# Latent key and value projections of the DSA branch moved to split float32r products, with operands placed in reused buffers

A Trainium2 kernel in raw Bass, reviewed for correctness before it was run.

## The reference

~~~python
import math
import jax
import jax.numpy as jnp
from jax import lax
import numpy as np
D_MODEL = 1024
BATCH = 1
SEQ = 256
DEPTH = 1
HEAD_DIM = 64
A_HEADS = 8
B_HEADS = 8
N_SELF_HEADS = A_HEADS + B_HEADS
W_A = A_HEADS * HEAD_DIM
W_B = B_HEADS * HEAD_DIM
MOBA_BLOCK = 256
MOBA_TOPK = 3
MOBA_Q_CHUNK = 64
Q_BLOCK = 128
DSA_KV_RANK = 256
IDX_HEADS = 8
IDX_DIM = 32
DSA_TOPK = 256
REL_BUCKETS = 32
REL_MAX_DIST = 128
X_HEADS = 4
W_X = X_HEADS * HEAD_DIM
MEM_LEN = 256
N_GROUPS = 4
EXPERTS_PER_GROUP = 8
N_EXPERTS = N_GROUPS * EXPERTS_PER_GROUP
EXPERT_TOPK = 2
D_EXPERT = 512
MOE_BLOCK = 256
EPS = 1e-6
NEG = -1e30
OFF_AQ = 0
OFF_AK = OFF_AQ + W_A
OFF_AV = OFF_AK + W_A
OFF_BQ = OFF_AV + W_A
OFF_CKV = OFF_BQ + W_B
OFF_IQ = OFF_CKV + DSA_KV_RANK
OFF_IK = OFF_IQ + IDX_HEADS * IDX_DIM
OFF_IW = OFF_IK + IDX_DIM
OFF_GA = OFF_IW + IDX_HEADS
OFF_GB = OFF_GA + D_MODEL
IN_COLS = OFF_GB + D_MODEL
kernel_name = 'hybrid_moba_dsa_hmoe_block'
def rms_norm(x, g):
    xf = x.astype(jnp.float32)
    y = xf * lax.rsqrt(jnp.mean(xf * xf, axis=-1, keepdims=True) + EPS)
    return (y * g.astype(jnp.float32)).astype(x.dtype)
def t5_bucket(dist):
    n = jnp.maximum(dist, 0)
    max_exact = REL_BUCKETS // 2
    nf = jnp.maximum(n, 1).astype(jnp.float32)
    large = max_exact + (jnp.log(nf / max_exact) / math.log(REL_MAX_DIST / max_exact)
                         * (REL_BUCKETS - max_exact)).astype(jnp.int32)
    large = jnp.minimum(large, REL_BUCKETS - 1)
    return jnp.where(n < max_exact, n, large)
def moba_attention(q, k, v, bias_tab):
    Bn, T, H, Dh = q.shape
    nkb = -(-T // MOBA_BLOCK)
    tp = nkb * MOBA_BLOCK
    pad = ((0, 0), (0, tp - T), (0, 0), (0, 0))
    kb = jnp.pad(k, pad).reshape(Bn, nkb, MOBA_BLOCK, H, Dh).transpose(0, 3, 1, 2, 4)
    vb = jnp.pad(v, pad).reshape(Bn, nkb, MOBA_BLOCK, H, Dh).transpose(0, 3, 1, 2, 4)
    kmean = jnp.mean(kb, axis=3)
    tk = min(MOBA_TOPK, nkb)
    scale = Dh ** -0.5
    bidx = jnp.arange(Bn)[:, None, None, None]
    hidx = jnp.arange(H)[None, None, :, None]
    hidx5 = jnp.arange(H)[None, None, :, None, None]
    inblk = jnp.arange(MOBA_BLOCK)
    blk_ids = jnp.arange(nkb)
    def chunk(i):
        q0 = i * MOBA_Q_CHUNK
        qb = lax.dynamic_slice_in_dim(q, q0, MOBA_Q_CHUNK, axis=1)
        tq = q0 + jnp.arange(MOBA_Q_CHUNK)
        own = q0 // MOBA_BLOCK
        gs = jnp.einsum('bchd,bhnd->bchn', qb, kmean).astype(jnp.float32)
        gs = jnp.where(blk_ids < own, gs, -jnp.inf)
        _, idx = lax.top_k(gs, tk)
        valid = idx < own
        k_sel = kb[bidx, hidx, idx]
        v_sel = vb[bidx, hidx, idx]
        pos = idx[..., None] * MOBA_BLOCK + inblk
        b_sel = bias_tab[hidx5, t5_bucket(tq[None, :, None, None, None] - pos)]
        l_sel = jnp.einsum('bchd,bchnkd->bchnk', qb, k_sel).astype(jnp.float32) * scale + b_sel
        l_sel = jnp.where(valid[..., None], l_sel, NEG).reshape(Bn, MOBA_Q_CHUNK, H, tk * MOBA_BLOCK)
        k_own = lax.dynamic_slice_in_dim(kb, own, 1, axis=2)[:, :, 0]
        v_own = lax.dynamic_slice_in_dim(vb, own, 1, axis=2)[:, :, 0]
        dist_own = tq[:, None] - (own * MOBA_BLOCK + inblk)[None, :]
        b_own = bias_tab[:, t5_bucket(dist_own)].transpose(1, 0, 2)[None]
        l_own = jnp.einsum('bchd,bhkd->bchk', qb, k_own).astype(jnp.float32) * scale + b_own
        l_own = jnp.where((dist_own >= 0)[None, :, None, :], l_own, NEG)
        p = jax.nn.softmax(jnp.concatenate([l_sel, l_own], axis=-1), axis=-1)
        n_sel = tk * MOBA_BLOCK
        p_sel = p[..., :n_sel].reshape(Bn, MOBA_Q_CHUNK, H, tk, MOBA_BLOCK).astype(v.dtype)
        p_own = p[..., n_sel:].astype(v.dtype)
        return (jnp.einsum('bchnk,bchnkd->bchd', p_sel, v_sel)
                + jnp.einsum('bchk,bhkd->bchd', p_own, v_own))
    out = lax.map(chunk, jnp.arange(T // MOBA_Q_CHUNK))
    return out.transpose(1, 0, 2, 3, 4).reshape(Bn, T, H, Dh)
def dsa_attention(q, k, v, q_idx, k_idx, w_idx, bias_tab):
    Bn, T, H, Dh = q.shape
    ksel = min(DSA_TOPK, T // 4)
    scale = Dh ** -0.5
    bidx = jnp.arange(Bn)[:, None, None]
    spos = jnp.arange(T)
    def chunk(i):
        q0 = i * Q_BLOCK
        qb = lax.dynamic_slice_in_dim(q, q0, Q_BLOCK, axis=1)
        qi = lax.dynamic_slice_in_dim(q_idx, q0, Q_BLOCK, axis=1)
        wi = lax.dynamic_slice_in_dim(w_idx, q0, Q_BLOCK, axis=1)
        tq = q0 + jnp.arange(Q_BLOCK)
        s = jax.nn.relu(jnp.einsum('bchd,bsd->bchs', qi, k_idx).astype(jnp.float32))
        s = jnp.einsum('bchs,bch->bcs', s, wi.astype(jnp.float32))
        s = jnp.where((spos[None, :] <= tq[:, None])[None], s, -jnp.inf)
        _, idx = lax.top_k(s, ksel)
        dist = tq[None, :, None] - idx
        k_g = k[bidx, idx]
        v_g = v[bidx, idx]
        bias = jnp.moveaxis(bias_tab[:, t5_bucket(dist)], 0, 2)
        l = jnp.einsum('bchd,bckhd->bchk', qb, k_g).astype(jnp.float32) * scale + bias
        l = jnp.where((dist >= 0)[:, :, None, :], l, NEG)
        p = jax.nn.softmax(l, axis=-1).astype(v.dtype)
        return jnp.einsum('bchk,bckhd->bchd', p, v_g)
    out = lax.map(chunk, jnp.arange(T // Q_BLOCK))
    return out.transpose(1, 0, 2, 3, 4).reshape(Bn, T, H, Dh)
def memory_cross_attention(h, m, wq, wk, wv, wo):
    Bn, T, _ = h.shape
    q = (h @ wq).reshape(Bn, T, X_HEADS, HEAD_DIM)
    km = (m @ wk).reshape(Bn, -1, X_HEADS, HEAD_DIM)
    vm = (m @ wv).reshape(Bn, -1, X_HEADS, HEAD_DIM)
    l = jnp.einsum('bthd,bmhd->bhtm', q, km).astype(jnp.float32) * HEAD_DIM ** -0.5
    p = jax.nn.softmax(l, axis=-1).astype(vm.dtype)
    o = jnp.einsum('bhtm,bmhd->bthd', p, vm).reshape(Bn, T, W_X)
    return o @ wo
def hier_moe(h, w_group, b_group, w_router, b_router, w1, w3, w2):
    Bn, T, D = h.shape
    N = Bn * T
    hf = h.reshape(N, D)
    g_logits = (hf @ w_group + b_group).astype(jnp.float32)
    g_prob = jax.nn.softmax(g_logits, axis=-1)
    g_sel = jnp.argmax(g_logits, axis=-1)
    g_w = jnp.take_along_axis(g_prob, g_sel[:, None], axis=1)
    e_logits = (hf @ w_router + b_router).astype(jnp.float32).reshape(N, N_GROUPS, EXPERTS_PER_GROUP)
    within = jnp.take_along_axis(e_logits, g_sel[:, None, None], axis=1)[:, 0]
    top_v, top_i = lax.top_k(within, EXPERT_TOPK)
    top_p = jax.nn.softmax(top_v, axis=-1)
    weight = g_w * top_p
    eid = g_sel[:, None] * EXPERTS_PER_GROUP + top_i
    A = N * EXPERT_TOPK
    e_flat = eid.reshape(A)
    tok = jnp.repeat(jnp.arange(N, dtype=jnp.int32), EXPERT_TOPK)
    w_flat = weight.reshape(A)
    counts = jax.ops.segment_sum(jnp.ones((A,), jnp.int32), e_flat, num_segments=N_EXPERTS)
    padded = ((counts + MOE_BLOCK - 1) // MOE_BLOCK) * MOE_BLOCK
    seg_end = jnp.cumsum(padded)
    seg_start = seg_end - padded
    first = jnp.cumsum(counts) - counts
    order = jnp.argsort(e_flat, stable=True)
    e_s = e_flat[order]
    dest = seg_start[e_s] + (jnp.arange(A) - first[e_s])
    R = A + N_EXPERTS * MOE_BLOCK
    NB = R // MOE_BLOCK
    row_tok = jnp.full((R,), N, jnp.int32).at[dest].set(tok[order])
    row_w = jnp.zeros((R,), jnp.float32).at[dest].set(w_flat[order])
    hpad = jnp.concatenate([hf, jnp.zeros((1, D), hf.dtype)], axis=0)
    xr = hpad[row_tok].reshape(NB, MOE_BLOCK, D)
    blk_e = jnp.minimum(jnp.searchsorted(seg_end, jnp.arange(NB) * MOE_BLOCK, side='right'),
                        N_EXPERTS - 1)
    def expert_block(args):
        xb, e = args
        return (jax.nn.silu(xb @ w1[e]) * (xb @ w3[e])) @ w2[e]
    yr = lax.map(expert_block, (xr, blk_e)).reshape(R, D)
    out = jnp.zeros((N + 1, D), jnp.float32).at[row_tok].add(yr.astype(jnp.float32) * row_w[:, None])
    return out[:N].astype(h.dtype).reshape(Bn, T, D)
def setup_inputs(seed: int = 0) -> dict:
    key = jax.random.key(seed)
    ks = jax.random.split(key, 26)
    def nrm(k, shape, scale):
        return jax.random.normal(k, shape, jnp.float32) * scale
    def gain(k, shape):
        return 1.0 + 0.02 * jax.random.normal(k, shape, jnp.float32)
    L = DEPTH
    return {
        'x': nrm(ks[0], (BATCH, SEQ, D_MODEL), 1.0),
        'mem': nrm(ks[1], (BATCH, MEM_LEN, D_MODEL), 1.0),
        'rel_bias': nrm(ks[2], (REL_BUCKETS, N_SELF_HEADS), 0.5),
        'final_norm': gain(ks[3], (D_MODEL,)),
        'norm_mix': gain(ks[4], (L, D_MODEL)),
        'w_in': nrm(ks[5], (L, D_MODEL, IN_COLS), D_MODEL ** -0.5),
        'ckv_norm': gain(ks[6], (L, DSA_KV_RANK)),
        'w_uk': nrm(ks[7], (L, DSA_KV_RANK, W_B), DSA_KV_RANK ** -0.5),
        'w_uv': nrm(ks[8], (L, DSA_KV_RANK, W_B), DSA_KV_RANK ** -0.5),
        'w_oa': nrm(ks[9], (L, W_A, D_MODEL), W_A ** -0.5),
        'w_ob': nrm(ks[10], (L, W_B, D_MODEL), W_B ** -0.5),
        'w_out': nrm(ks[11], (L, D_MODEL, D_MODEL), D_MODEL ** -0.5),
        'norm_x': gain(ks[12], (L, D_MODEL)),
        'mem_norm': gain(ks[13], (L, D_MODEL)),
        'wq_x': nrm(ks[14], (L, D_MODEL, W_X), D_MODEL ** -0.5),
        'wk_x': nrm(ks[15], (L, D_MODEL, W_X), D_MODEL ** -0.5),
        'wv_x': nrm(ks[16], (L, D_MODEL, W_X), D_MODEL ** -0.5),
        'wo_x': nrm(ks[17], (L, W_X, D_MODEL), W_X ** -0.5),
        'norm_moe': gain(ks[18], (L, D_MODEL)),
        'w_group': nrm(ks[19], (L, D_MODEL, N_GROUPS), D_MODEL ** -0.5),
        'b_group': nrm(ks[20], (L, N_GROUPS), 0.01),
        'w_router': nrm(ks[21], (L, D_MODEL, N_EXPERTS), D_MODEL ** -0.5),
        'b_router': nrm(ks[22], (L, N_EXPERTS), 0.01),
        'w1': nrm(ks[23], (L, N_EXPERTS, D_MODEL, D_EXPERT), D_MODEL ** -0.5),
        'w3': nrm(ks[24], (L, N_EXPERTS, D_MODEL, D_EXPERT), D_MODEL ** -0.5),
        'w2': nrm(ks[25], (L, N_EXPERTS, D_EXPERT, D_MODEL), D_EXPERT ** -0.5),
    }
def reference(x, mem, rel_bias, final_norm, norm_mix, w_in, ckv_norm, w_uk, w_uv, w_oa, w_ob,
              w_out, norm_x, mem_norm, wq_x, wk_x, wv_x, wo_x, norm_moe, w_group, b_group,
              w_router, b_router, w1, w3, w2):
    Bn, T, _ = x.shape
    bias_a = rel_bias[:, :A_HEADS].T
    bias_b = rel_bias[:, A_HEADS:].T
    idx_scale = (IDX_HEADS ** -0.5) * (IDX_DIM ** -0.5)
    for l in range(DEPTH):
        h = rms_norm(x, norm_mix[l])
        z = h @ w_in[l]
        qa = z[..., OFF_AQ:OFF_AK].reshape(Bn, T, A_HEADS, HEAD_DIM)
        ka = z[..., OFF_AK:OFF_AV].reshape(Bn, T, A_HEADS, HEAD_DIM)
        va = z[..., OFF_AV:OFF_BQ].reshape(Bn, T, A_HEADS, HEAD_DIM)
        oa = moba_attention(qa, ka, va, bias_a).reshape(Bn, T, W_A) @ w_oa[l]
        qb = z[..., OFF_BQ:OFF_CKV].reshape(Bn, T, B_HEADS, HEAD_DIM)
        ckv = rms_norm(z[..., OFF_CKV:OFF_IQ], ckv_norm[l])
        kb = (ckv @ w_uk[l]).reshape(Bn, T, B_HEADS, HEAD_DIM)
        vb = (ckv @ w_uv[l]).reshape(Bn, T, B_HEADS, HEAD_DIM)
        q_idx = z[..., OFF_IQ:OFF_IK].reshape(Bn, T, IDX_HEADS, IDX_DIM)
        k_idx = z[..., OFF_IK:OFF_IW]
        w_idx = z[..., OFF_IW:OFF_GA] * idx_scale
        ob = dsa_attention(qb, kb, vb, q_idx, k_idx, w_idx, bias_b).reshape(Bn, T, W_B) @ w_ob[l]
        ga = jax.nn.sigmoid(z[..., OFF_GA:OFF_GB])
        gb = jax.nn.sigmoid(z[..., OFF_GB:IN_COLS])
        x = x + (ga * oa + gb * ob) @ w_out[l]
        x = x + memory_cross_attention(rms_norm(x, norm_x[l]), rms_norm(mem, mem_norm[l]),
                                       wq_x[l], wk_x[l], wv_x[l], wo_x[l])
        x = x + hier_moe(rms_norm(x, norm_moe[l]), w_group[l], b_group[l], w_router[l],
                         b_router[l], w1[l], w3[l], w2[l])
    return rms_norm(x, final_norm)
_drawn_inputs = setup_inputs
def setup_inputs(seed=0):
    import zlib
    import numpy as np
    out = dict(_drawn_inputs(seed))
    spreads = {}
    factors = {'final_norm': 9.034,
     'ckv_norm': 4.828,
     'norm_x': 4.887,
     'mem_norm': 4.769,
     'b_group': 33.496,
     'b_router': 43.473,
     'norm_moe': 8.0}
    for name, (base, spread) in spreads.items():
        noise = np.random.default_rng([zlib.crc32(name.encode()), seed]).standard_normal(out[name].shape)
        drawn = base * np.exp(spread * noise) if base else spread * noise
        out[name] = jnp.asarray(drawn.astype(out[name].dtype))
    for name, factor in factors.items():
        out[name] = (out[name] * factor).astype(out[name].dtype)
    return out
~~~

## The kernel before

This version passed the check below.

Parts that the change does not touch are left out, as marked.

~~~python
import math
from contextlib import ExitStack
import numpy as np
import concourse.bass as bass
from concourse import mybir
ALU = mybir.AluOpType
ACT = mybir.ActivationFunctionType
AX_X = mybir.AxisListType.X
F32 = mybir.dt.float32
F32R = mybir.dt.float32r
I32 = mybir.dt.int32
BF16 = mybir.dt.bfloat16
P = 128
T, D = 256, 1024
TT = T // P
KD = D // P
HEADS, HD = 8, 64
W_HEADS = HEADS * HD
RANK = 256
IDX_HEADS, IDX_DIM = 8, 32
TOPK = min(256, T // 4)
BUCKETS, MAX_DIST = 32, 128
MEM, X_HEADS = 256, 4
W_X = X_HEADS * HD
GROUPS, PER_GROUP = 4, 8
EXPERTS = GROUPS * PER_GROUP
D_E = 512
FC = D_E // P
N_RT = GROUPS + EXPERTS
RT_ROWS = 64
EPS = 1e-6
NEG = -1e30
TAKEN = -3e38
SCALE = HD ** -0.5
C_AQ, C_AK, C_AV, C_BQ = (i * W_HEADS for i in range(4))
C_CKV = 4 * W_HEADS
C_IQ = C_CKV + RANK
C_IK = C_IQ + IDX_HEADS * IDX_DIM
C_GA = C_IK + IDX_DIM + IDX_HEADS
C_GB = C_GA + D
SLOTS = 32
SHARE = P // SLOTS
STEPS = EXPERTS // SHARE
ROUNDS = T // SLOTS
RING = 3
MOE_SLOTS = [7, 1, 2, 0, 8, 3, 9, 4, 5, 6, 10]
MOE_RING = len(MOE_SLOTS)
EXTRA_UNIT = 3
EXTRA_ASKED = 1
EARLY_HALF = {8: 0, 9: 0, 10: 0, 11: 1}
EARLY_PAIR = {4: "km", 1: "out0", 2: "out2"}
AGAIN_RING = 8
SLOT = 4096
SLICE = SLOT // SHARE
MOE_CHUNKS = 12
FIRST_GATHERS = [(6, (0,)), (7, (1,)), (2, (2, 3)), (3, (4, 5)), (6, (6, 7))]
UNROLL = 2
TURNS = STEPS // UNROLL
TURN_CHUNKS = UNROLL * MOE_CHUNKS
ALL_UNITS = STEPS * MOE_CHUNKS
K_ID, K_CAUSAL, K_SLOT = 0, P, 4 * P
K_KEPT = K_SLOT + SLOTS
K_LT, K_ONE = K_KEPT, K_KEPT + P
K_N = K_ONE + P
FAR = 1024
def shape_constants():
# ... lines 67 to 77 left out
    b = np.zeros((BUCKETS, T + P), np.float32)
    for m, n in enumerate(dist):
        if n < 0:
            continue
# ... lines 82 to 86 left out
JOBS = (["iq", "ikw", "ckv", "aq0", "aq1", "ckvT", "ak0", "ak1", "av0", "av1"]
        + [f"ga{i}" for i in range(4)]
        + ["bq0", "bq1", "kb0", "kb1", "vb0", "vb1", "gb0", "gb1", "oa0", "oa1", "gb2", "oa2", "gb3", "oa3"]
        + [f"ob{i}" for i in range(4)] + ["km"]
        + [f"out{i}" for i in range(4)] + ["qx0", "qx1", "vm", "ox0", "ox1"]
        + [f"xo{i}" for i in range(4)])
CHUNKS = ["ckv_iq", "aq", "ak", "av", "ga0", "ga1", "bq", "uk_uv", "gb0", "gb1",
          "oa", "ob", "kx_qx", "out0", "out1", "vx_ox"]
CHUNK_SLOT = [c % RING for c in range(len(CHUNKS) - 1)] + [6]
LAST_JOB = {"ckv_iq": "ckv", "aq": "aq1", "ak": "ak1", "av": "av1", "ga0": "ga1", "ga1": "ga3",
            "uk_uv": "vb1", "bq": "bq1", "gb0": "gb1", "gb1": "gb3", "oa": "oa3", "ob": "ob3", "out0": "out1",
            "out1": "out3", "kx_qx": "qx", "vx_ox": "xo3"}
PARTS = {"uk_uv": 2, "out0": 2, "out1": 2, "kx_qx": 2, "vx_ox": 2}
assert CHUNK_SLOT[-1] == MOE_SLOTS[-2]
SPLITS = (["iq", "ikw", "ckv", "aq0", "aq1", "ak0", "ak1", "av0", "av1"] + [f"ga{i}" for i in range(4)]
          + ["bq0", "bq1", "gb0", "gb1", "oa0", "oa1", "gb2", "oa2", "gb3", "oa3"]
          + [f"ob{i}" for i in range(4)] + ["km"] + [f"out{i}" for i in range(4)] + ["qx", "vm"])
assert SPLITS.index("qx") % 2 == EARLY_HALF[8] and SPLITS[-1] == "vm"
STEP_JOBS = [("av0", "av1"), ("ga0", "ga1"), ("ga2", "ga3"), ("bq0", "bq1"), (None, "gb0"), ("gb1", "oa0"),
             ("oa1", "gb2"), ("oa2", "gb3"), ("oa3", None)]
POOL_LOW = ()
IKW = 3 * IDX_DIM + IDX_HEADS
def low_parts(name):
    by_pool = name in POOL_LOW
    return by_pool, sum((n in POOL_LOW) == by_pool for n in SPLITS[:SPLITS.index(name) + 1])
def landed(name):
    c = CHUNKS.index(name)
    s = CHUNK_SLOT[c]
    return s, 16 * sum(PARTS.get(CHUNKS[i], 1) for i in range(c + 1) if CHUNK_SLOT[i] == s)
def front_parts(s):
    return sum(PARTS.get(name, 1) for name, slot in zip(CHUNKS, CHUNK_SLOT) if slot == s)
def ring_place(q):
    return q - 1 if q > EXTRA_UNIT else q
def unit_landed(q):
    i = ring_place(q)
    s = MOE_SLOTS[i % MOE_RING]
    return s, 16 * (front_parts(s) + i // MOE_RING + 1)
def again_landed(j):
    i = (ALL_UNITS - 1 - AGAIN_RING + j % AGAIN_RING) % MOE_RING
    s = MOE_SLOTS[i]
    first_time = len(range(i, ALL_UNITS - 1, MOE_RING))
    return s, 16 * (front_parts(s) + first_time + j // AGAIN_RING + 1)
def decoder_layer(nc, x, mem, rel_bias, final_norm, norm_mix, w_in, ckv_norm, w_uk, w_uv, w_oa, w_ob,
                  w_out, norm_x, mem_norm, wq_x, wk_x, wv_x, wo_x, norm_moe, w_group, b_group,
                  w_router, b_router, w1, w3, w2, consts, buckets, below, out):
    with ExitStack() as ctx:
        def sb(name, shape, dt=F32):
            return ctx.enter_context(nc.sbuf_tensor(name, shape, dt))
        def sem(name):
            return ctx.enter_context(nc.semaphore(name))
        slots_own = sb("slots_own", [P, RING, SLOT])
        with ExitStack() as early:
            def sb_early(name, shape):
                return early.enter_context(nc.sbuf_tensor(name, shape, F32R))
            o_parts = sb_early("o_parts", [P, 4, 4, T])
            w_high = sb_early("w_high", [P, 2, 2048])
            w_low = sb_early("w_low", [P, 2, 2048])
        oA, oB = (o_parts[:, 0], o_parts[:, 1]), (o_parts[:, 2], o_parts[:, 3])
        tT_high, tT_low = (o_parts[:, i:i + 2].rearrange("p a b t -> p (a b) t") for i in (0, 2))
        slots_late = sb("slots_late", [P, 3, SLOT])
        attn_data = sb("attn_data", [P, 2, SLOT])
        x_sb = sb("x_sb", [P, TT, D])
        xn = sb("xn", [P, TT, D])
        with ExitStack() as early:
            h_high, h_low = (early.enter_context(nc.sbuf_tensor(f"h_{p}", [P, KD, T], F32R)) for p in ("high", "low"))
        slot_last = sb("slot_last", [P, SLOT])
        with ExitStack() as early:
            mT_high, mT_low = (early.enter_context(nc.sbuf_tensor(f"mT_{p}", [P, KD, T], F32R)) for p in ("high", "low"))
        slot_spare = sb("slot_spare", [P, SLOT])
        slot_mixed = sb("slot_mixed", [P, SLOT])
        ring = ([slots_own[:, i, :] for i in range(RING)] + [slots_late[:, i, :] for i in range(3)]
                + [attn_data[:, i, :] for i in range(2)] + [slot_last[:], slot_spare[:], slot_mixed[:]])
        ga = slot_mixed[:, 0:2048].rearrange("p (a b) -> p a b", a=KD)
        probT = slot_mixed[:, 2048:3584].rearrange("p (i h c) -> p i h c", i=2, h=2)
        ckvn = slot_mixed[:, 3584:4096].rearrange("p (t r) -> p t r", t=TT)
        slot_extra = sb("slot_extra", [P, SLOT])
        gb = slot_extra[:, 0:2048].rearrange("p (a b) -> p a b", a=KD)
        bias = attn_data[:, 0, :].rearrange("p (h c) -> p h c", h=2 * HEADS)
        aqT, akT = (attn_data[:, 1, i * 1024:(i + 1) * 1024].rearrange("p (a b) -> p a b", a=4) for i in range(2))
        av = attn_data[:, 1, 3072:4096].rearrange("p (a b) -> p a b", a=TT)
        bqT = slot_extra[:, 2048:3072].rearrange("p (a b) -> p a b", a=4)
        vb = slot_extra[:, 3072:4096].rearrange("p (a b) -> p a b", a=TT)
        iqT = sb("iqT", [P, 2, T])
        with ExitStack() as early:
            ikT = early.enter_context(nc.sbuf_tensor("ikT", [P, T], F32))
        exact = sb("exact", [P, 4 * P], BF16)
        iw = sb("iw", [P, TT, IDX_HEADS])
        memory_kv_data = sb("memory_kv_data", [P, D])
        kbT = memory_kv_data[:].rearrange("p (a b) -> p a b", a=4)
        kmT = memory_kv_data[:, 0:512].rearrange("p (a b) -> p a b", a=2)
        vm = memory_kv_data[:, 512:1024].rearrange("p (a b) -> p a b", a=2)
        score = sb("score", [P, 3 * P])
        logit = xn[:].rearrange("p a b -> p (a b)")[:, 0:12 * P].rearrange("p (i h c) -> p i h c", i=2, h=2)
        const = sb("const", [P, K_KEPT])
        w_ikw = bqT.rearrange("p a b -> p (a b)")[:, 0:KD * (IDX_DIM + IDX_HEADS)].rearrange("p (k n) -> p k n", k=KD)
        w_rt = sb("w_rt", [P, KD, RT_ROWS])
        b_rt = sb("b_rt", [P, GROUPS + EXPERTS])
        gain = sb("gain", [P, 5, KD])
        qscale = sb("qscale", [P, TT])
        gain_c = sb("gain_c", [P, 2])
        rel_sb = sb("rel_sb", [BUCKETS, 2 * HEADS])
        half = sb("half", [P, 2])
        ssq = sb("ssq", [P, 6, 2])
        var = sb("var", [P, 6, 2])
        ssq_left = sb("ssq_left", [P, 1, 2])
        var_left = sb("var_left", [P, 2])
        rstd = sb("rstd", [P, 6, 2])
# ... lines 194 to 216 left out
        iwT = memory_kv_data[0:IDX_HEADS, 0:T]
        ckvT = iqT
        qxT = iqT
        unpicked = score
# ... lines 221 to 239 left out
        ps = ctx.enter_context(nc.psum_tensor("ps", [P, 8, 512], F32))
        turned = ps[:, 2:6, :].rearrange("p b (k t) -> p (b k) t", k=2)
        bias_dram = nc.dram_tensor("bias_rows_dram", [2 * HEADS, T + P], F32).ap()
        bias_rep = nc.dram_tensor("bias_rep_dram", [2 * HEADS, P, T + P], F32).ap()
# ... lines 244 to 284 left out
        xpT_done, xpT_copied_a, xpT_copied_v = sem("xpT_done"), sem("xpT_copied_a"), sem("xpT_copied_v")
        xresid_set = sem("xresid_set")
        router_set, xturned, xT_copied = sem("router_set"), sem("xturned"), sem("xT_copied")
        rows_done, rows_copied = sem("rows_done"), sem("rows_copied")
        logits_done, rank_done, count_done, count_read, qscale_set = (
            sem("logits_done"), sem("rank_done"), sem("count_done"), sem("count_read"), sem("qscale_set"))
        rexp_asked, rexp_set = sem("rexp_asked"), sem("rexp_set")
        routed, most_set = sem("routed"), sem("most_set")
        sel_set, xe_done, xe_copied, selwT_done, selwT_copied = (
            sem("sel_set"), sem("xe_done"), sem("xe_copied"), sem("selwT_done"), sem("selwT_copied"))
        silu_set, act_set, actT_done, actT_copied = (
            sem("silu_set"), sem("act_set"), sem("actT_done"), sem("actT_copied"))
        y_left_done, y_copied_a, y_copied_v, added = (
            sem("y_left_done"), sem("y_copied_a"), sem("y_copied_v"), sem("added"))
        summed, again_done, fsq, frstd_set, out_written = (
            sem("summed"), sem("again_done"), sem("fsq"), sem("frstd_set"), sem("out_written"))
        left_weighted, left_set = sem("left_weighted"), sem("left_set")
        var_left_set, last_half_in = sem("var_left_set"), sem("last_half_in")
        out_set = [sem(f"out_set{t}") for t in range(TT)]
        dve_step, pool_step = sem("dve_step"), sem("pool_step")
        sel_made, moved = sem("sel_made"), sem("moved")
        exact_in, exact_set = sem("exact_in"), sem("exact_set")
        first_done, first_copied = sem("first_done"), sem("first_copied")
        ikw_in = sem("ikw_in")
        iw_turned, keys_set, iw_scaled = sem("iw_turned"), sem("keys_set"), sem("iw_scaled")
        chunk_asked = sem("chunk_asked")
        def job(name):
            j = JOBS.index(name)
            return j % 2, j // 2 + 1
        def job_computed(eng, name):
            b, n = job(name)
            eng.wait_ge(proj_done[b], n)
            return ps[:, b, :]
        def job_evacuated(eng, name):
            b, n = job(name)
            eng.wait_ge(proj_free[b], n)
        def evacuates(ins, name):
            ins.then_inc(proj_free[job(name)[0]], 1)
        def chunk(name):
            return ring[CHUNK_SLOT[CHUNKS.index(name)]]
        def w512(name):
            return chunk(name).rearrange("p (k n) -> p k n", k=KD)
        def halves(name):
            return chunk(name).rearrange("p (a k n) -> p a k n", a=2, k=KD)
        def weights(name):
            if name in ("iq", "ckv"):
                return "ckv_iq", halves("ckv_iq")[:, ("iq", "ckv").index(name)]
            if name in ("km", "qx"):
                return "kx_qx", halves("kx_qx")[:, ("km", "qx").index(name)]
            if name == "vm":
                return "vx_ox", halves("vx_ox")[:, 0]
            stem, i = name[:-1], int(name[-1])
            if stem in ("oa", "ob"):
                return stem, chunk(stem).rearrange("p (k n) -> p k n", k=4)[:, :, 256 * i:256 * i + 256]
            if stem == "out":
                return f"out{i // 2}", halves(f"out{i // 2}")[:, i % 2]
            c = f"{stem}{i // 2}" if stem in ("ga", "gb") else stem
            return c, w512(c)[:, :, 256 * (i % 2):256 * (i % 2) + 256]
        def part(buf, name):
            k, n = (KD, IKW) if name == "ikw" else weights(name)[1].shape[1:]
            return buf[:, SPLITS.index(name) % 2, 0:k * n].rearrange("p (k n) -> p k n", k=k)
        def pieces(name, buf):
            dst = part(buf, name)
# ... lines 348 to 350 left out
            return [(keys, dst[:, :, 0:3 * IDX_DIM].rearrange("p k (j d) -> p k j d", j=3)),
                    (w_ikw[:, :, IDX_DIM:], dst[:, :, 3 * IDX_DIM:])]
        def chunk_landed(eng, name):
            s, v = landed(name)
            eng.wait_ge(slot_in[s], v)
        def weights_landed(eng, name):
            if name == "ikw":
                eng.wait_ge(ikw_in, 16)
            else:
                chunk_landed(eng, weights(name)[0])
        def by_depths(buf, i):
            return buf[:, KD // 2 * i:KD // 2 * i + KD // 2, :]
# ... lines 363 to 365 left out
        def low_weights(eng, name):
            eng.wait_ge(split_high, SPLITS.index(name) + 1)
            for (src, low), (_, high) in zip(pieces(name, w_low), pieces(name, w_high)):
                m = eng.tensor_tensor(low, src, high.bitcast(F32), ALU.subtract)
            m.then_inc(low_set[low_parts(name)[0]], 1)
        w_in2, w_out2 = w_in[0], w_out[0]
        block = ctx.enter_context(nc.Block())
        @block.sync
        def _(sp):
# ... lines 375 to 525 left out
            for q in range(MOE_RING + 1, ALL_UNITS):
                i = ring_place(q) - MOE_RING
                if i == 0:
                    sp.wait_ge(first_half_used, 1)
                    s = MOE_SLOTS[0]
                    sp.dma_start(ring[s][:, 0:SLOT // 2].unsqueeze(1),
                                 expert_weights[0][:, SHARE:SHARE + 1, 0:SLOT // 2]).then_inc(refill_in, 16)
                    sp.wait_ge(chunk_used, 1)
                    sp.dma_start(ring[s][:, SLOT // 2:].unsqueeze(1),
                                 expert_weights[0][:, SHARE:SHARE + 1, SLOT // 2:]).then_inc(slot_in[s], 16)
                    continue
                sp.wait_ge(chunk_used, (i if i < EXTRA_UNIT else i + 1) + 1)
# ... lines 538 to 563 left out
        def _(pe):
# ... lines 565 to 582 left out
            def h_ready(n):
# ... lines 584 to 586 left out
                return ready
            def begin(name):
                b, n = job(name)
                if n > 1:
                    pe.wait_ge(proj_free[b], n - 1)
                return ps[:, b, :]
            def end(ins, name):
                ins.then_inc(proj_done[job(name)[0]], 1)
            def columns(name, w, src, blocks, width):
                o = begin(name)
                kk = w.shape[1]
# ... lines 598 to 602 left out
                return m
            def rows(name, w, src, tiles, c0, n):
                o = begin(name)
                kk = w.shape[1]
# ... lines 607 to 612 left out
            def split_columns(name, src, ready=None):
# ... lines 614 to 616 left out
                for low in range(2):
                    if low:
                        weights_split(pe, name)
                    else:
                        pe.wait_ge(split_high, SPLITS.index(name) + 1)
                    for i in range(2):
                        c = slice(i * P, i * P + P)
# ... lines 624 to 631 left out
            def split_rows(name, src, ready=None, between=None, inside=None):
                o = begin(name)
                wh, wl = part(w_high, name), part(w_low, name)
                for low in range(2):
# ... lines 636 to 639 left out
                    else:
                        pe.wait_ge(split_high, SPLITS.index(name) + 1)
                    for t in range(TT):
                        for k in range(KD):
# ... lines 644 to 690 left out
            o = begin("ikw")
            pe.wait_ge(split_high, SPLITS.index("ikw") + 1)
            wh, wl = part(w_high, "ikw"), part(w_low, "ikw")
            for j, (w, x_) in enumerate(((wh, h_high), (wh, h_low), (wl, h_high))):
# ... lines 695 to 723 left out
            turn(mem_sb, mem_scaled)
            job_evacuated(pe, "ckv")
            o = begin("ckvT")
            for r in range(2):
                for t in range(TT):
                    m = pe.transpose(o[:, r * T + t * P:r * T + (t + 1) * P],
                                     ckvn[:, t, r * P:(r + 1) * P], ident)
            end(m, "ckvT")
            split_columns("ak0", h)
            split_columns("ak1", h)
            def scores(n):
                if n == 0:
                    for name in ("aq0", "aq1", "ak0", "ak1"):
                        job_evacuated(pe, name)
                if n == 4:
                    for name in ("bq0", "bq1", "kb0", "kb1"):
                        job_evacuated(pe, name)
                if n >= 2:
                    pe.wait_ge(s_read, n - 1)
                q, k = (aqT, akT) if n < 4 else (bqT, kbT)
                for rows_of, keys in ((slice(0, P), slice(0, P)), (slice(P, T), slice(0, T))):
                    for h in range(2):
                        r, b = slice(HD * h, HD * h + HD), 2 + 2 * (n % 2) + h
                        to = slice(rows_of.start, rows_of.start + keys.stop)
                        m = pe.matmul(ps[:, b, to], q[r, n % 4, rows_of], k[r, n % 4, keys], start=True, stop=True)
                m.then_inc(s_done, 1)
            def turn_probs(n):
# ... lines 751 to 754 left out
                    if n >= 1:
                        pe.wait_ge((probT_copied_a, probT_copied_v)[h], n)
                    for c in range(3):
                        m = pe.transpose(ps[:, 6 + h, c * P:(c + 1) * P], logit[:, n % 2, h, c * P:(c + 1) * P], ident)
                    m.then_inc(probT_done, 1)
            def weigh(n):
                if n == 0:
                    job_evacuated(pe, "av0")
                    job_evacuated(pe, "av1")
                if n == 4:
                    job_evacuated(pe, "vb0")
                    job_evacuated(pe, "vb1")
                pe.wait_ge(probT_copied_a, n + 1)
                pe.wait_ge(probT_copied_v, n + 1)
                v = av if n < 4 else vb
                c0 = (n % 4) * P
                for t, s, c in ((0, 0, 0), (1, 0, 1), (1, 1, 2)):
                    for h in range(2):
                        r = slice(HD * h, HD * h + HD)
                        m = pe.matmul(ps[r, 6 + t, 3 * P:4 * P], v[:, s, c0 + HD * h:c0 + HD * h + HD],
                                      probT[:, n % 2, h, c * P:(c + 1) * P], start=(s == 0), stop=(s == t),
                                      skip_group_check=True)
                m.then_inc(o_done, 1)
            def latent():
                job_evacuated(pe, "ckvT")
                chunk_landed(pe, "uk_uv")
                w = chunk("uk_uv")[:, 0:2048].rearrange("p (a k n) -> p a k n", a=2, k=2)
                columns("kb0", w[:, 0], ckvT, (0, 1), T)
                columns("kb1", w[:, 0], ckvT, (2, 3), T)
                rows("vb0", w[:, 1], ckvT, (0,), 0, 512)
                rows("vb1", w[:, 1], ckvT, (1,), 0, 512)
            def gate_or_a(name):
                if name is None:
                    return
                if name == "oa0":
                    pe.wait_ge(o_split, 4)
                split_columns(name, oA if name[:2] == "oa" else h)
            def first_of_b():
                o = begin("ob0")
                pe.wait_ge(split_high, SPLITS.index("ob0") + 1)
                wh, wl = part(w_high, "ob0"), part(w_low, "ob0")
                def products(ks, w, srcs, last=False):
                    for i in range(2):
                        for k in ks:
                            for src in srcs:
                                m = pe.matmul(o[:, i * T:(i + 1) * T], w[:, k, i * P:i * P + P], src[:, k, :],
                                              start=(i + k == 0 and w is wh and src is oB[0]),
                                              stop=(last and k == 3), skip_group_check=True)
                    return m
                products(range(3), wh, oB)
                weigh(7)
                weights_split(pe, "ob0")
                products(range(3), wl, oB[:1])
                pe.wait_ge(o_split, 8)
                products((3,), wh, oB)
                end(products((3,), wl, oB[:1], last=True), "ob0")
            pe.wait_ge(h_low_set, 8)
            split_rows("av0", h)
# ... lines 813 to 837 left out
            def query_products(c, o, ks, low=False):
                for k in ks:
                    if not low and c == 0:
                        h_ready(2)(k)
                    for x_ in ((tT_high,) if low else (tT_high, tT_low)):
                        m = pe.matmul(o[:, 0:T], (qx_low if low else qx_high)[:, k, c * P:c * P + P], x_[:, k, :],
                                      start=(k == 0 and not low and x_ is tT_high), stop=(low and k == KD - 1),
                                      skip_group_check=True)
                return m
            q0 = begin("qx0")
            pe.wait_ge(split_high, SPLITS.index("qx") + 1)
            query_products(0, q0, range(4))
            turn_residual(3)
# ... lines 851 to 1109 left out
        def _(act):
# ... lines 1111 to 1138 left out
            for i, signal in enumerate((iq_first_high, split_high)):
                act.wait_ge(iq_in[i], 16)
                act.activation(by_depths(part(w_high, "iq"), i), by_depths(weights("iq")[1], i), ACT.Copy).then_inc(signal, 1)
            act.wait_ge(gain0_set, 1)
            for b in range(2, 4):
# ... lines 1144 to 1148 left out
            act.activation(ikT[2 * IDX_DIM:3 * IDX_DIM, :], o[2 * IDX_DIM:3 * IDX_DIM, 0:T], ACT.Copy)
            act.activation(ikT[3 * IDX_DIM:, :], o[2 * IDX_DIM:3 * IDX_DIM, 0:T], ACT.Copy).then_inc(keys_set, 1)
            act.wait_ge(keys_set, 2)
            act.wait_ge(iw_scaled, 1)
# ... lines 1153 to 1164 left out
            act.wait_ge(rstd_set[0], 2)
            act.activation(mem_sb[:, 0, :], mem_sb[:, 0, :], ACT.Copy, scale=rstd[:, 1, 0:1]).then_inc(mem_scaled[0], 1)
            act.wait_ge(idx_done, 2)
            act.wait_ge(idx_added, 1)
# ... lines 1169 to 1179 left out
            for name, buf in (("aq", aqT), ("ak", akT)):
# ... lines 1181 to 1183 left out
                if name == "aq":
                    for b in range(4):
                        split_turned(1, b, 1, mT_high)
                    o = job_computed(act, "ckvT")
                    for r in range(2):
                        m = act.activation(ckvT[:, r, :], o[:, r * T:(r + 1) * T], ACT.Copy, scale=gain_c[:, r:r + 1])
                    evacuates(m, "ckvT")
            def exps(n):
                act.wait_ge(max_set, n + 1)
                for h in range(2):
                    for t in range(TT):
                        seg = slice(0, P) if t == 0 else slice(P, 3 * P)
                        j = 2 * h + t
                        m = act.activation(logit[:, n % 2, h, seg], logit[:, n % 2, h, seg], ACT.Exp,
                                           bias=nmax[:, n, j:j + 1], accum_out=esum[:, n, j:j + 1])
                m.then_inc(exp_set, 1)
            def copy_probT(n):
                act.wait_ge(probT_done, 2 * n + 1)
                if n >= 2:
                    act.wait_ge(o_done, n - 1)
                act.activation(probT[:, n % 2, 0, :], ps[:, 6, 0:3 * P], ACT.Copy).then_inc(probT_copied_a, 1)
            def copy_o(n):
                act.wait_ge(o_done, n + 1)
                dst = (oA if n < 4 else oB)[0][:, n % 4, :]
                act.activation(dst.rearrange("p (t c) -> p t c", t=TT), ps[:, 6:8, 3 * P:4 * P],
                               ACT.Copy).then_inc(o_copied, 1)
            def gate_job(branch, i):
                o = job_computed(act, f"{branch}{i}")
# ... lines 1212 to 1219 left out
            for i in range(2):
                copy_job(f"av{i}", av[:, :, 256 * i:256 * i + 256], by_rows)
                after(f"av{i}")
                if i == 0:
                    exps(0)
            for n in range(1, 9):
                if n == 4:
                    act.wait_ge(exact_set, 1)
                    copy_job("kb0", pair(kbT, 0))
                    copy_job("kb1", pair(kbT, 1))
                    copy_job("vb0", vb[:, 0, :])
                    copy_job("vb1", vb[:, 1, :])
                ahead, between = STEP_JOBS[n]
                if ahead:
                    evacuate_job(ahead)
                    after(ahead)
                copy_probT(n - 1)
                if n < 8:
                    exps(n)
                if between:
                    evacuate_job(between)
                copy_o(n - 1)
                if between:
                    after(between)
            for i in range(4):
                after(f"ob{i}")
                act.wait_ge(merge_added, i + 1)
                act.activation(pair(h_high, i), pair(ga, i), ACT.Copy).then_inc(merge_high, 1)
            copy_job("km", kmT.rearrange("p a b -> p (a b)"))
            after("km")
            act.wait_ge(small_in, 16 * 5)
            for i in range(4):
                if i < 3:
                    after(f"out{i}")
                if i:
                    split_turned(2, i - 1, 2, tT_high)
            act.wait_ge(resid_set, 4)
            square(x_sb[:, 0, :], 2, 0, xn[:, 0, :], squares[0])
            split_turned(2, 3, 2, tT_high)
            after("out3")
            for c in range(2):
                copy_job(f"qx{c}", qxT[:, c, :], lambda o: o[:, 0:T])
            def cross_exp(h):
                act.wait_ge(xmax_set, h + 1)
                for t in range(TT):
                    m = act.activation(xprob[:, h, t, :], ps[:, 2 + h, t * MEM:(t + 1) * MEM], ACT.Exp,
                                       scale=qscale[:, t:t + 1], bias=xnmax[:, h, t:t + 1],
                                       accum_out=xsum[:, h, t:t + 1])
                m.then_inc(xexp_set, 1)
            def cross_copy(h):
                act.wait_ge(xpT_done, h + 1)
                act.activation(xprobT[:, h].rearrange("p a b -> p (a b)"), ps[:, 6, :], ACT.Copy).then_inc(xpT_copied_a, 1)
            cross_exp(0)
            cross_exp(1)
# ... lines 1274 to 1280 left out
            for i in range(4):
                act.wait_ge(xturned, i + 1)
                act.activation(xT[:, 4 * (i % 2):4 * (i % 2) + 4, (i // 2) * P:(i // 2 + 1) * P],
                               ps[:, 2 + i, :].rearrange("p (k t) -> p k t", k=4), ACT.Copy).then_inc(xT_copied, 1)
                if i == 1:
                    square(x_sb[:, 0, :], 3, 0, xn[:, 0, :], squares[0])
            act.wait_ge(rows_done, 1)
            act.activation(logit_rows[:, 0, :], ps[:, 6, 0:P], ACT.Copy).then_inc(rows_copied, 1)
            act.wait_ge(rstd_set[0], 4)
            scaled(x_sb[:, 0, :], 3, 0).then_inc(xn_set[0], 1)
# ... lines 1291 to 1295 left out
            def expert_step(it):
                act.wait_ge(selwT_done, it + 2)
                act.wait_ge(added, it + 1)
                act.activation(selwT, ps[:, 7, 0:T], ACT.Copy).then_inc(selwT_copied, 1)
                act.wait_ge(chunk_used, it * MOE_CHUNKS + 8)
                act.wait_ge(act_set, it + 1)
                act.activation(silu_sb, ps[:, 4, :].rearrange("p (q f) -> p f q", f=FC), ACT.Silu).then_inc(silu_set, 1)
                act.wait_ge(y_left_done, it + 1)
                act.activation(y_sb[:, 0:512], ps[:, 4, :], ACT.Copy).then_inc(y_copied_a, 1)
            for signal in (selwT_copied, y_copied_a):
                act.sem_inc(signal, 1)
# ... lines 1307 to 1327 left out
            for t in range(TT):
                act.wait_ge(frstd_set, t + 1)
                act.wait_ge(left_weighted, t + 1)
                act.activation(xn[:, t, 0:512], xn[:, t, 0:512], ACT.Copy, scale=rstd[:, 5, t:t + 1]).then_inc(left_set, 1)
        @block.vector
        def _(dve):
# ... lines 1334 to 1373 left out
            for i in range(2):
                dve.wait_ge((iq_first_high, split_high)[i], 1)
                dve.tensor_tensor(by_depths(part(w_low, "iq"), i), by_depths(weights("iq")[1], i),
                                  by_depths(part(w_high, "iq"), i).bitcast(F32),
                                  ALU.subtract).then_inc((iq_first_low, low_set[0])[i], 1)
            for b in range(4):
                split_turned(0, b, 0, h_high, h_low)
# ... lines 1381 to 1466 left out
            def split_o(n):
                dve.wait_ge(o_copied, n + 1)
                high, low = oA if n < 4 else oB
                dve.tensor_tensor(low[:, n % 4, :].rearrange("p (t c) -> p t c", t=TT), ps[:, 6:8, 3 * P:4 * P],
                                  high[:, n % 4, :].bitcast(F32).rearrange("p (t c) -> p t c", t=TT),
                                  ALU.subtract).then_inc(o_split, 1)
            def pair(buf, i):
                return buf[:, 2 * i:2 * i + 2, :].rearrange("p a b -> p (a b)")
            def evacuate_a(name):
                if name and name[:2] == "oa":
                    o = job_computed(dve, name)
                    part_a = pair(ga, int(name[2]))
                    evacuates(dve.tensor_tensor(part_a, o, part_a, ALU.mult), name)
            logits(0)
            after("av0")
            normalise(0)
            after("av1")
            for n in range(1, 9):
                ahead, between = STEP_JOBS[n]
                evacuate_a(ahead)
                copy_probT(n - 1)
                if n < 8:
                    logits(n)
                if ahead:
                    after(ahead)
                if n < 8:
                    normalise(n)
                if n == 5:
                    dve.wait_ge(gates_set, 1)
                evacuate_a(between)
                split_o(n - 1)
                if between:
                    after(between)
            dve.wait_ge(gates_set, 2)
            for i in range(4):
                o = job_computed(dve, f"ob{i}")
                evacuates(dve.tensor_tensor(pair(gb, i), o, pair(gb, i), ALU.mult), f"ob{i}")
                job_evacuated(dve, f"ob{i}")
                job_evacuated(dve, f"oa{i}")
                dve.tensor_tensor(pair(ga, i), pair(ga, i), pair(gb, i), ALU.add).then_inc(merge_added, 1)
                after(f"ob{i}")
                dve.wait_ge(merge_high, i + 1)
                dve.tensor_tensor(pair(h_low, i), pair(ga, i), pair(h_high, i).bitcast(F32),
                                  ALU.subtract).then_inc(merged_set, 1)
            after("km")
            def add_residual(name, part_x, signal, shaped=lambda o: o):
                o = job_computed(dve, name)
                evacuates(dve.tensor_tensor(part_x, shaped(o), part_x, ALU.add), name)
                job_evacuated(dve, name)
                dve.sem_inc(signal, 1)
            dve.wait_ge(small_in, 16 * 5)
            dve.memset(w_rt[:, :, N_RT:], 0.0)
            dve.tensor_tensor(both_halves, ident[:, 0:N_RT], ident[:, RT_ROWS:RT_ROWS + N_RT], ALU.add)
            dve.tensor_tensor(w_rt[:, :, 0:N_RT], w_rt[:, :, 0:N_RT],
                              gain[:, 4, :].unsqueeze(2).to_broadcast([P, KD, N_RT]), ALU.mult).then_inc(router_set, 1)
            for i in range(4):
                add_residual(f"out{i}", x_sb[:, :, 256 * i:256 * i + 256], resid_set,
                             lambda o: o.rearrange("p (t n) -> p t n", t=TT))
# ... lines 1525 to 1594 left out
            dve.tensor_tensor(rt[:, 10], em, wanted[:, :, 1, 0:1].to_broadcast([P, TT, EXPERTS]),
                              ALU.subtract).then_inc(rexp_asked, 1)
            weight = rt[:, 11]
            place = rt[:, 9]
# ... lines 1599 to 1716 left out
NAMES = ["x", "mem", "rel_bias", "final_norm", "norm_mix", "w_in", "ckv_norm", "w_uk", "w_uv", "w_oa", "w_ob",
         "w_out", "norm_x", "mem_norm", "wq_x", "wk_x", "wv_x", "wo_x", "norm_moe", "w_group", "b_group",
         "w_router", "b_router", "w1", "w3", "w2"]
def kernel(**inputs):
# ... lines 1721 to 1725 left out
    args = [nc.dram_tensor(f"in_{n}", a.shape, mybir.dt.from_np(a.dtype), kind="ExternalInput").ap()
            for n, a in arrays.items()]
    out = nc.dram_tensor("out", (1, T, D), F32, kind="ExternalOutput").ap()
# ... lines 1729 to 1732 left out
~~~

## The change

The change computes `kb` and `vb` from the latent with three float32r products (high·high, high·low, low·high) in place of full fp32 matmuls, as the projections in `SPLITS` already do. ScalarE makes the high parts of the up-projection weights and of `ckvT`. VectorE then subtracts in place to make the low parts, both at the end of attention step 2, before TensorE reaches the latent jobs. No SBUF is added: the weights use both halves of ring slot 1, the latent's high part takes the place of `ckvn`, and its low part overwrites `ckvT`.

~~~diff
--- before.py
+++ after.py
@@ -133,8 +133,12 @@
         def sb(name, shape, dt=F32):
             return ctx.enter_context(nc.sbuf_tensor(name, shape, dt))
         def sem(name):
             return ctx.enter_context(nc.semaphore(name))
+        with ExitStack() as early:
+            assert CHUNK_SLOT[CHUNKS.index("uk_uv")] == 1
+            early.enter_context(nc.sbuf_tensor("place_0", [P, SLOT], F32))
+            latent_w = early.enter_context(nc.sbuf_tensor("latent_w", [P, 2, 2, 2, 512], F32R))
         slots_own = sb("slots_own", [P, RING, SLOT])
         with ExitStack() as early:
             def sb_early(name, shape):
                 return early.enter_context(nc.sbuf_tensor(name, shape, F32R))
@@ -152,8 +156,11 @@
         slot_last = sb("slot_last", [P, SLOT])
         with ExitStack() as early:
             mT_high, mT_low = (early.enter_context(nc.sbuf_tensor(f"mT_{p}", [P, KD, T], F32R)) for p in ("high", "low"))
         slot_spare = sb("slot_spare", [P, SLOT])
+        with ExitStack() as early:
+            early.enter_context(nc.sbuf_tensor("mixed_first", [P, 3584], F32))
+            latent_x_high = early.enter_context(nc.sbuf_tensor("latent_x_high", [P, 2, T], F32R))
         slot_mixed = sb("slot_mixed", [P, SLOT])
         ring = ([slots_own[:, i, :] for i in range(RING)] + [slots_late[:, i, :] for i in range(3)]
                 + [attn_data[:, i, :] for i in range(2)] + [slot_last[:], slot_spare[:], slot_mixed[:]])
         ga = slot_mixed[:, 0:2048].rearrange("p (a b) -> p a b", a=KD)
@@ -165,8 +172,10 @@
         aqT, akT = (attn_data[:, 1, i * 1024:(i + 1) * 1024].rearrange("p (a b) -> p a b", a=4) for i in range(2))
         av = attn_data[:, 1, 3072:4096].rearrange("p (a b) -> p a b", a=TT)
         bqT = slot_extra[:, 2048:3072].rearrange("p (a b) -> p a b", a=4)
         vb = slot_extra[:, 3072:4096].rearrange("p (a b) -> p a b", a=TT)
+        with ExitStack() as early:
+            latent_x_low = early.enter_context(nc.sbuf_tensor("latent_x_low", [P, 2, T], F32R))
         iqT = sb("iqT", [P, 2, T])
         with ExitStack() as early:
             ikT = early.enter_context(nc.sbuf_tensor("ikT", [P, T], F32))
         exact = sb("exact", [P, 4 * P], BF16)
@@ -305,8 +314,9 @@
         sel_made, moved = sem("sel_made"), sem("moved")
         exact_in, exact_set = sem("exact_in"), sem("exact_set")
         first_done, first_copied = sem("first_done"), sem("first_copied")
         ikw_in = sem("ikw_in")
+        latent_high, latent_low = sem("latent_high"), sem("latent_low")
         iw_turned, keys_set, iw_scaled = sem("iw_turned"), sem("keys_set"), sem("iw_scaled")
         chunk_asked = sem("chunk_asked")
         def job(name):
             j = JOBS.index(name)
@@ -775,15 +785,27 @@
                                       probT[:, n % 2, h, c * P:(c + 1) * P], start=(s == 0), stop=(s == t),
                                       skip_group_check=True)
                 m.then_inc(o_done, 1)
             def latent():
-                job_evacuated(pe, "ckvT")
-                chunk_landed(pe, "uk_uv")
-                w = chunk("uk_uv")[:, 0:2048].rearrange("p (a k n) -> p a k n", a=2, k=2)
-                columns("kb0", w[:, 0], ckvT, (0, 1), T)
-                columns("kb1", w[:, 0], ckvT, (2, 3), T)
-                rows("vb0", w[:, 1], ckvT, (0,), 0, 512)
-                rows("vb1", w[:, 1], ckvT, (1,), 0, 512)
+                pe.wait_ge(latent_low, 1)
+                (wh, wl), (xh, xl) = (latent_w[:, 1], latent_w[:, 0]), (latent_x_high, latent_x_low)
+                products = ((wh, xh), (wh, xl), (wl, xh))
+                for i in range(2):
+                    o = begin(f"kb{i}")
+                    for c in range(2):
+                        to = slice((2 * i + c) * P, (2 * i + c + 1) * P)
+                        for r in range(2):
+                            for j, (w, x_) in enumerate(products):
+                                m = pe.matmul(o[:, c * T:(c + 1) * T], w[:, 0, r, to], x_[:, r, :],
+                                              start=(r + j == 0), stop=(r == 1 and j == 2))
+                    end(m, f"kb{i}")
+                for t in range(TT):
+                    o = begin(f"vb{t}")
+                    for r in range(2):
+                        for j, (w, x_) in enumerate(products):
+                            m = pe.matmul(o, x_[:, r, t * P:(t + 1) * P], w[:, 1, r, :],
+                                          start=(r + j == 0), stop=(r == 1 and j == 2))
+                    end(m, f"vb{t}")
             def gate_or_a(name):
                 if name is None:
                     return
                 if name == "oa0":
@@ -1240,8 +1262,13 @@
                     evacuate_job(between)
                 copy_o(n - 1)
                 if between:
                     after(between)
+                if n == 2:
+                    chunk_landed(act, "uk_uv")
+                    act.activation(latent_w[:, 1], latent_w[:, 0].bitcast(F32), ACT.Copy)
+                    job_evacuated(act, "ckvT")
+                    act.activation(latent_x_high[:], ckvT[:], ACT.Copy).then_inc(latent_high, 1)
             for i in range(4):
                 after(f"ob{i}")
                 act.wait_ge(merge_added, i + 1)
                 act.activation(pair(h_high, i), pair(ga, i), ACT.Copy).then_inc(merge_high, 1)
@@ -1496,8 +1523,13 @@
                 evacuate_a(between)
                 split_o(n - 1)
                 if between:
                     after(between)
+                if n == 2:
+                    dve.wait_ge(latent_high, 1)
+                    dve.tensor_tensor(latent_w[:, 0], latent_w[:, 0].bitcast(F32), latent_w[:, 1].bitcast(F32), ALU.subtract)
+                    dve.tensor_tensor(latent_x_low[:], ckvT[:], latent_x_high[:].bitcast(F32),
+                                      ALU.subtract).then_inc(latent_low, 1)
             dve.wait_ge(gates_set, 2)
             for i in range(4):
                 o = job_computed(dve, f"ob{i}")
                 evacuates(dve.tensor_tensor(pair(gb, i), o, pair(gb, i), ALU.mult), f"ob{i}")
~~~

## The check

The check is the build for the chip, then a run in the instruction-level simulator with its race detector on. The run must end, and the outputs must be finite and agree with the reference within bounds. The ways it can end:

A. it passes
B. a data race: two accesses to the same memory (SBUF, PSUM or DRAM) that nothing orders, a PSUM bank conflict among them
C. a semaphore race: a wait that different increments can meet, or an increment or clear that is not ordered with a wait and can change what the wait sees
D. deadlock or hang: instructions wait on each other for ever, whether the build finds the cycle, the simulator stops, or the run times out
E. NaN or inf turns up in an output or on the way
F. wrong values: finite, but they differ from the reference by more than the check allows
G. a read of memory that was never written or still holds another tile's data, or an access out of bounds
H. the build refuses the kernel: no space, an operand or instruction that the hardware rules do not allow, or a check of the builder such as low-precision accumulation
I. the chip stops the program with an error

## The review, before the run

**Addresses.**
- `place_0` is 4096 words, so `latent_w` covers ring slot 1. `uk_uv` is chunk 7, and 7 % 3 = 1, as the assert says.
- The chunk fills words 0..2047 in `(a k n)` order, which is `latent_w[:, 0]`. The high part goes to words 2048..4095.
- `mixed_first` is 3584 words, so `latent_x_high` lies exactly on `ckvn`. `latent_x_low` lies exactly on `iqT`, which is `ckvT`.
- Both subtractions are elementwise over identical addresses, so working in place is safe.

**Slot 1.**
- The previous tenant is `ga0`, last read by the split of `ga1` (`LAST_JOB`). Its k-major layout makes the first half overlap both of its jobs, so the `uk_uv` DMA must already follow that split.
- ScalarE waits `chunk_landed(act, "uk_uv")`. That is `slot_in[1]` ≥ 16·(1+1+2) = 64, so both DMA parts are in.
- The next tenant is `oa`, chunk 10, released by `vb1`. `vb1` now ends after every read of both halves, so the old release still holds. It also keeps the semaphore from passing 64 before ScalarE's wait.

**`ckvn` to `latent_x_high`.**
- The TensorE transposes read `ckvn` before `ckvT` is computed. ScalarE writes the new data only after `job_evacuated(act, "ckvT")`, that is `proj_free[1]` ≥ 3.
- The same wait covers ScalarE's read of its own earlier output.
- `probT` stops at word 3584, so there is no overlap.
- The expert load into the upper half of `slot_mixed` must already wait for `probT`'s last use in `weigh(7)`. TensorE issues that after the latent jobs.

**`ckvT` to `latent_x_low`.**
- VectorE overwrites only after `latent_high`, which sits on ScalarE's second copy. Completion in order covers the first copy too, as in `exps`.
- TensorE waits `latent_low`, on the second subtraction, which covers both low parts and transitively both high parts.
- `qxT` reuses the bytes much later, behind its own job.

**Deadlock.**
- `kb0` is job 16: bank 0, n = 9. `begin` needs eight evacuations, including `bq0`, which ScalarE does in step 3. So `latent()` cannot precede step 3 on TensorE.
- ScalarE's and VectorE's work up to the end of step 2 needs TensorE only through `ga3`, `scores(2)` and `weigh(1)`.
- `bq0` and `bq1` are split in `after("ga2")` and `after("ga3")`, before the new waits.
- The `uk_uv` load hangs on a split made in step 0. ScalarE copies `kb0` at n = 4, after the new block. No cycle appears.

**Semaphores.** `latent_high` and `latent_low` each get one increment and one wait of 1. Two more semaphores are added.

**Matmul shapes and flags.**
- Key blocks are `(2*i+c)*P`, matching the old `(0,1)` and `(2,3)`.
- Each half bank has six products. `start` holds only for r = 0, j = 0, and `stop` only for r = 1, j = 2.
- The second half's start clears the bank's bits. The PSUM page of the Trainium skill says that clears bits and not data, and the first group is already complete.
- `vb` takes `x_` as stationary, with 512 output columns filling one bank.

**Dtypes and numerics.**
- All four float32r operands are written as float32r by ScalarE or VectorE, and the subtractions read F32 views. The pattern matches `low_weights`.
- Only low·low is dropped. `kb` and `vb` do not feed the top-k selection.

**Least trusted.** Aliases in the omitted lines could use the upper half of slot 1, or words 3584..4095 of `slot_mixed`, between steps 2 and 4. Slot 1 belongs to the weight ring throughout, and `ckvn` has a named partition of its slot, so a hidden tenant is unlikely. The omitted release of `oa` is the other dependence. It already had to wait for TensorE's last read in `vb1`.

A 79%, B 7%, C 2%, D 3%, E 1%, F 3%, G 1%, H 3%, I 1%
Forecast: A

## The result

The version read memory that it had not written, or went out of bounds.

~~~text
RuntimeError: Attempt to read data for sbuf tensor latent_w (id: 7) accessed memory that's potentially conflicting with
  - slots_own (line 134, 
~~~

## The repair

A later version passed the same check. Against the failing version:

~~~diff
--- before.py
+++ after.py
@@ -1259,19 +1259,19 @@
                 if n < 8:
                     exps(n)
                 if between:
                     evacuate_job(between)
                 copy_o(n - 1)
                 if between:
                     after(between)
                 if n == 2:
                     chunk_landed(act, "uk_uv")
-                    act.activation(latent_w[:, 1], latent_w[:, 0].bitcast(F32), ACT.Copy)
+                    act.activation(latent_w[:, 1], chunk("uk_uv")[:, 0:2048].rearrange("p (a k n) -> p a k n", a=2, k=2), ACT.Copy)
                     job_evacuated(act, "ckvT")
                     act.activation(latent_x_high[:], ckvT[:], ACT.Copy).then_inc(latent_high, 1)
             for i in range(4):
                 after(f"ob{i}")
                 act.wait_ge(merge_added, i + 1)
                 act.activation(pair(h_high, i), pair(ga, i), ACT.Copy).then_inc(merge_high, 1)
             copy_job("km", kmT.rearrange("p a b -> p (a b)"))
             after("km")
             act.wait_ge(small_in, 16 * 5)
@@ -1520,19 +1520,20 @@
                     normalise(n)
                 if n == 5:
                     dve.wait_ge(gates_set, 1)
                 evacuate_a(between)
                 split_o(n - 1)
                 if between:
                     after(between)
                 if n == 2:
                     dve.wait_ge(latent_high, 1)
-                    dve.tensor_tensor(latent_w[:, 0], latent_w[:, 0].bitcast(F32), latent_w[:, 1].bitcast(F32), ALU.subtract)
+                    dve.tensor_tensor(latent_w[:, 0], chunk("uk_uv")[:, 0:2048].rearrange("p (a k n) -> p a k n", a=2, k=2),
+                                      latent_w[:, 1].bitcast(F32), ALU.subtract)
                     dve.tensor_tensor(latent_x_low[:], ckvT[:], latent_x_high[:].bitcast(F32),
                                       ALU.subtract).then_inc(latent_low, 1)
             dve.wait_ge(gates_set, 2)
             for i in range(4):
                 o = job_computed(dve, f"ob{i}")
                 evacuates(dve.tensor_tensor(pair(gb, i), o, pair(gb, i), ALU.mult), f"ob{i}")
                 job_evacuated(dve, f"ob{i}")
                 job_evacuated(dve, f"oa{i}")
                 dve.tensor_tensor(pair(ga, i), pair(ga, i), pair(gb, i), ALU.add).then_inc(merge_added, 1)
~~~

## Which parts matter

Each of these was run through the same check:

- only the part of the repair at lines 1268 to 1268 (from `act.activation(latent_w[:, 1], latent_w[:, 0].bitcast(F32), ACT.Copy)`) of the failing version: read memory that it had not written, or went out of bounds, as before
- only the part of the repair at lines 1529 to 1529 (from `dve.tensor_tensor(latent_w[:, 0], latent_w[:, 0].bitcast(F32), latent_`) of the failing version: read memory that it had not written, or went out of bounds, as before

## Why

The fault is one of names, not of addresses. `latent_w` is a second SBUF tensor laid over ring slot 1, which belongs to `slots_own`. The chunk `uk_uv` is delivered through the ring: `chunk("uk_uv")` is `ring[CHUNK_SLOT[7]]`, 7 % 3 = 1, so `slots_own[:, 1, :]`. Its 2048 words per partition are therefore written as `slots_own`.

At the end of step 2 ScalarE waits for that load and then runs `act.activation(latent_w[:, 1], latent_w[:, 0].bitcast(F32), ACT.Copy)`. Its input is words 0..2047 of the slot under the name `latent_w`. No instruction has yet written those words under that name. In the simulator they still belong to `slots_own`, and it refuses this read of bytes that belong to another tensor. The message fits: a read "for sbuf tensor latent_w" that is "potentially conflicting with" `slots_own`. `.bitcast(F32)` changes the dtype of the view and leaves the tensor the same.

There is a second such read. VectorE's `dve.tensor_tensor(latent_w[:, 0], latent_w[:, 0].bitcast(F32), latent_w[:, 1].bitcast(F32), ALU.subtract)` takes the same words as its first input. ScalarE has by then written only `latent_w[:, 1]`, so the first half is still owned by `slots_own`. VectorE waits on `latent_high`, which ScalarE raises with its second copy, after its own read, so in the failing version ScalarE's read comes first.

The repair changes both inputs to `chunk("uk_uv")[:, 0:2048].rearrange("p (a k n) -> p a k n", a=2, k=2)`, the name under which the DMA wrote. The outputs stay `latent_w[:, 1]` and `latent_w[:, 0]`. Those writes hand the bytes to `latent_w`, so the later reads of `latent_w[:, 1]` by VectorE and of both halves by TensorE are accepted.

Each line was also run alone and failed with the same class. With only line 1268 changed, VectorE's old read remains. With only line 1529 changed, ScalarE's old read remains. Both lines are needed, and together they are the whole repair; no line of it is unrelated.

The new inputs cover the same words in the same order as `latent_w[:, 0]`, and no wait or semaphore changed. So the repair satisfies the ownership check and does not alter which bytes are read or when.

The rest of the change passes as it stood. `latent_x_low` over `ckvT` already reads by the old name (`ckvT[:]`) and writes by the new one.

The printed message is cut off and names no instruction. That ScalarE's read raised it follows from code order. The messages of the two partial runs are not printed either; only their class is known.

## On a chip

Only the checker objects, as far as the code shows: both names give the same start address, element order and 4-byte width, and `chunk_landed(act, "uk_uv")` orders the load before the reads. This rests on the code and on the Trainium skill's SBUF page, which describes an operand as a start address with steps and counts, so nothing in it carries a tensor's name; no chip run is shown.

## The review in hindsight

The review gave G 1% and forecast a pass. The step that went wrong is under Addresses: "The chunk fills words 0..2047 in `(a k n)` order, which is `latent_w[:, 0]`." The arithmetic is right, but equal addresses were taken as enough to make the read legal. Which tensor name last wrote those bytes was never asked.

It then said "The pattern matches `low_weights`". That holds for the dtypes, but not for the name under which the source is read. Where the kernel splits `iq`, ScalarE reads `by_depths(weights("iq")[1], i)`, a ring name, and writes `w_high`. VectorE subtracts from the same ring name and writes `w_low`. Neither of these two instructions reads its source under the tensor name that it writes.

The contrast also stood inside the change. `latent_x_low` is computed from `ckvT[:]`, the name that was written, while the line above it reads `latent_w[:, 0]`, which no instruction had written. Following each new tensor to its first write would have shown that the first access to `latent_w[:, 0]` is a read.

The closing doubt looked for hidden tenants in the omitted lines; the conflict lay between two names in plain view.

## What to carry to other kernels

When a separately allocated tensor is laid over an existing buffer, find the first access to each part of it. If that access is a read such as the two here, the simulator refuses it, even when the bytes at that address are present and ordered. Read the old contents through the name that wrote them, and use the new name only from its first write on. Check every reader separately: here two engines made the same read, and repairing either one alone still failed.
